# A change to a kernel

A Trainium2 kernel in raw Bass. Each change is traced through the code before it is run; then its result is given, and at the end why.

## The inputs

From the reference program:

~~~python
D_MODEL = 1024
BATCH = 1
SEQ = 256
DEPTH = 2
GRID_W = 64
CTX_LEN = 256
HEADS_A = 4
HD_A = 64
VD_A = 2 * HD_A
WIDTH_A = HEADS_A * VD_A
HEADS_B = 4
KV_HEADS_B = 2
REP_B = HEADS_B // KV_HEADS_B
HD_B = 64
WIDTH_B = HEADS_B * HD_B
WINDOW = 128
BLOCK = 128
CONV_CH = 256
CONV_K = 31
MIX_WIDTH = WIDTH_A + WIDTH_B + CONV_CH
SEG_QA = HEADS_A * 2 * HD_A
SEG_KA = HEADS_A * 2 * HD_A
SEG_VA = HEADS_A * VD_A
SEG_QB = HEADS_B * HD_B
SEG_KB = KV_HEADS_B * HD_B
SEG_VB = KV_HEADS_B * HD_B
SEG_UC = 2 * CONV_CH
IN_WIDTH = SEG_QA + SEG_KA + SEG_VA + SEG_QB + SEG_KB + SEG_VB + SEG_UC
SPLIT_POINTS = (SEG_QA,
                SEG_QA + SEG_KA,
                SEG_QA + SEG_KA + SEG_VA,
                SEG_QA + SEG_KA + SEG_VA + SEG_QB,
                SEG_QA + SEG_KA + SEG_VA + SEG_QB + SEG_KB,
                SEG_QA + SEG_KA + SEG_VA + SEG_QB + SEG_KB + SEG_VB)
N_EXPERTS = 16
N_GROUPS = 4
EXPERTS_PER_GROUP = N_EXPERTS // N_GROUPS
TOP_K = 2
def setup_inputs(seed: int = 0) -> dict:
    key = jax.random.key(seed)
    ks = jax.random.split(key, 24)
    D = D_MODEL
    def nrm(k, shape, s):
        return jax.random.normal(k, shape, jnp.float32) * s
    return {
        'x': nrm(ks[0], (BATCH, SEQ, D), 1.0),
        'c': nrm(ks[1], (BATCH, D), 1.0),
        'ctx': nrm(ks[2], (BATCH, CTX_LEN, D), 1.0),
        'c_ctx': nrm(ks[3], (D,), 1.0),
        'w_ada': nrm(ks[4], (DEPTH, D, 6 * D), 0.5 * D ** -0.5),
        'b_ada': nrm(ks[5], (DEPTH, 6 * D), 0.02),
        'g_mix': 1.0 + nrm(ks[6], (DEPTH, D), 0.05),
        'w_in': nrm(ks[7], (DEPTH, D, IN_WIDTH), D ** -0.5),
        'diff_lambda': nrm(ks[8], (DEPTH, 4, HD_A), 0.1),
        'diff_norm_g': 1.0 + nrm(ks[9], (DEPTH, VD_A), 0.05),
        'attn_sink': nrm(ks[10], (DEPTH, HEADS_B), 0.5),
        'conv_w': nrm(ks[11], (DEPTH, CONV_K, CONV_CH), CONV_K ** -0.5),
        'conv_b': nrm(ks[12], (DEPTH, CONV_CH), 0.02),
        'conv_ln_g': 1.0 + nrm(ks[13], (DEPTH, CONV_CH), 0.05),
        'conv_ln_b': nrm(ks[14], (DEPTH, CONV_CH), 0.02),
        'w_out': nrm(ks[15], (DEPTH, MIX_WIDTH, D), MIX_WIDTH ** -0.5),
        'g_ffn': 1.0 + nrm(ks[16], (DEPTH, D), 0.05),
        'router_w': nrm(ks[17], (D, N_EXPERTS), D ** -0.5),
        'router_bias': nrm(ks[18], (N_EXPERTS,), 0.01),
        'w1': nrm(ks[19], (DEPTH, N_EXPERTS, D, EXPERT_FF), D ** -0.5),
        'w3': nrm(ks[20], (DEPTH, N_EXPERTS, D, EXPERT_FF), D ** -0.5),
        'w2': nrm(ks[21], (DEPTH, N_EXPERTS, EXPERT_FF, D), EXPERT_FF ** -0.5),
        'g_final': 1.0 + nrm(ks[22], (D,), 0.05),
    }
def setup_inputs(seed=0):
    import zlib
    import numpy as np
    out = dict(_drawn_inputs(seed))
    spreads = {}
    factors = {'diff_lambda': 2.881,
     'attn_sink': 25.563,
     'conv_b': 6.345,
     'conv_ln_g': 3.389,
     'conv_ln_b': 8.0,
     'diff_norm_g': 3.422}
    for name, (base, spread) in spreads.items():
        noise = np.random.default_rng([zlib.crc32(name.encode()), seed]).standard_normal(out[name].shape)
        drawn = base * np.exp(spread * noise) if base else spread * noise
        out[name] = jnp.asarray(drawn.astype(out[name].dtype))
    for name, factor in factors.items():
        out[name] = (out[name] * factor).astype(out[name].dtype)
    return out
~~~

## The kernel

This version passes the check below. Parts that the changes do not touch are left out, as marked.

~~~python
import itertools
import math
from contextlib import ExitStack
import concourse.bass as bass
import numpy as np
from concourse import mybir
P = 128
D = 1024
KD = D // P
S_LAT = 256
S_CTX = 256
TOK = S_LAT + S_CTX
TILES = TOK // P
DEPTH = 2
GRID_W = 64
HD = 64
BLK_A, BLK_B = 4, 2
BLK = BLK_A + BLK_B
VW = 512 + 128
# ... lines 20 to 22 left out
E_N, E_G, E_F = 16, 4, 512
SLOT = 32
SLOT_BITS = SLOT.bit_length() - 1
NG = P // SLOT
NW = D // NG
NCF = E_F // P
BMAX = 2 * TOK // SLOT + E_N
CB = BMAX + 4
# ... lines 31 to 36 left out
CHUNK = 512
QUADS = 6 * D // CHUNK // 4
OUT_N = D // CHUNK
RING = 6
HT_HOME, AREA_HOME, SPLIT_HOME, SPARE_HOME, LATE_HOME = range(RING, RING + 5)
HOMES = RING + 5
DRAINED = 3
B_W13, B_W2, B_SUM = 2, 3, 4
LATE = (1, 1)
C_ID, C_TRI, C_ONE = 0, 128, 256
C_ROPE = 384
C_MASK = C_ROPE + 2 * 128
C_I16 = C_MASK + 2 * 256
# ... lines 50 to 57 left out
C_SINK = C_RB + E_N
C_ZERO = C_SINK + DEPTH * 4
C_W = C_ZERO + P
# ... lines 61 to 65 left out
def parameter_rows(inputs):
    rows = np.zeros((P, P + 256 + DEPTH * 4 * HD), np.float32)
# ... lines 68 to 112 left out
def bank_plan():
    uses, plan, turn = [0] * 8, {}, {}
    def put(key, banks=range(8), bank=None):
# ... lines 116 to 123 left out
        nq = TILES if l == 0 else 2
# ... lines 125 to 140 left out
        turn[tuple(range(8))] = 1 + l
# ... lines 142 to 203 left out
def ring_plan():
    uses, order, front, experts = [0] * HOMES, list(range(RING)), [], []
    for l in range(DEPTH):
# ... lines 207 to 212 left out
        turn = [order[(len(names) + n) % RING] for n in range(RING)]
# ... lines 214 to 217 left out
        row, last = [], {}
# ... lines 219 to 236 left out
    last = {j[0]: j for j in in_jobs(l)}
# ... lines 238 to 255 left out
def t_jobs(l):
    return [(n, m) for n, (_, u) in enumerate(units_of(l)) for m in range(1 if u < BLK_A else 2)]
# ... lines 258 to 263 left out
    nq = units[-1][0] + 1
# ... lines 265 to 301 left out
    nq = TILES if l == 0 else 2
# ... lines 303 to 306 left out
def hybrid_moe_kernel(nc, A):
# ... lines 308 to 311 left out
    with ctx:
        def sb(name, shape, dt=fp32):
            return ctx.enter_context(nc.sbuf_tensor(name, shape, dt))
        def sem(name):
            return ctx.enter_context(nc.semaphore(name))
# ... lines 317 to 320 left out
        XG = sb("XG", [P, TILES + 2, D])
        X = XG[:, 0:TILES]
        gate = XG[:, TILES:TILES + 2]
        cst = sb("cst", [P, C_W])
# ... lines 325 to 340 left out
        ss = sb("ss", [P, TILES])
        ms = sb("ms", [P, TILES])
        rstd = sb("rstd", [P, TILES])
# ... lines 344 to 352 left out
        AW = 2560 + 2 * 3072 + 1024 + 1144 + 1024 + 3840
        area = sb("area", [P, AW])
        at = [0]
        def cut(width, start=None):
            if start is not None:
                at[0] = start
            piece = area[:, at[0]:at[0] + width]
            at[0] += width
            assert at[0] <= AW, at[0]
            return piece
# ... lines 363 to 366 left out
        ZP_AT = at[0]
        zpad = cut(2 * 2 * (S_LAT + 2 * PADC)).rearrange("p (c s t) -> p c s t", c=2, s=2)
        acc = cut(2 * TOK).rearrange("p (c t) -> p c t", c=2)
        S1 = at[0]
# ... lines 371 to 373 left out
        O = [cut(BLK * P), area[:, ZP_AT:ZP_AT + BLK * P]]
# ... lines 375 to 390 left out
        rows_in = area[:, ROWS_AT:at[0]]
        late_rows = slice(P, at[0] - ROWS_AT)
        late_cst = slice(P, C_W)
# ... lines 394 to 399 stand in the diff
        RW = TILES * E_N
        e_s, e_b, e_t = (cut(RW).rearrange("p (t e) -> p t e", e=E_N) for _ in range(3))
# ... lines 402 to 427 left out
        TK = cut(CB)
# ... lines 429 to 437 left out
        oht = cut(S_LAT)
        G0 = [cut(NW) for _ in range(2)]
        ROWS0 = cut(S_LAT)
        ymx = cut(NW)
        ym = cut(2 * NW, max(at[0], 2 * D))
        of_cond = [cut(CB) for _ in range(2)]
        GB_AT = at[0]
# ... lines 445 to 454 stand in the diff
        U7_AT = HTR_AT - UNIT
        piece_step = HTR_AT - EX_AT
        assert EX_AT + UNIT // 2 <= U7_AT and HTR_AT + UNIT // 2 <= R_AT and EX_AT + 2 * piece_step <= AW
        assert EX_AT >= 2 * D and U7_AT >= 9 * D // 2
# ... lines 459 to 464 stand in the diff
        SQ[1], SQ[3] = YA[1], YB[3]
        ROWS1 = area[:, AW - UNIT // 2:AW - UNIT // 2 + S_LAT]
        assert YM_AT <= AW - UNIT // 2 and UNIT // 2 >= S_LAT + NW + D
        FFN0 = [area[:, c:c + 2 * D].rearrange("p (v d) -> p v d", v=2) for c in (7 * D, AW - 2 * D)]
        GAIN = [area[:, AW - CHUNK:AW], acc[:, 0, 0:CHUNK]]
        ps = ctx.enter_context(nc.psum_tensor("ps", [P, 8, CHUNK], fp32))
        modD = nc.dram_tensor("mod_rows", [DEPTH, 2, 6 * D], fp32).ap()
        h2D = [nc.dram_tensor(f"h2_rows_{l}", [routed(l), D], fp32).ap() for l in range(DEPTH)]
        yD = nc.dram_tensor("expert_rows", [2 * TOK, D], fp32).ap()
# ... lines 474 to 476 left out
        ring_free = sems("ring_free", HOMES)
# ... lines 478 to 486 left out
        phase = sem("phase")
# ... lines 488 to 514 left out
        gate2_in = sem("ffn_gate_in")
# ... lines 516 to 519 left out
        ss2 = sems("squares2", DEPTH)
        rs2 = sems("rstd2", DEPTH)
        h2_done = sems("h2_made", DEPTH)
        h2_out = sems("h2_stored", DEPTH)
# ... lines 524 to 529 left out
        sums_full = sem("token_sums_made")
# ... lines 531 to 536 left out
        w2_full = sems("w2_product", DEPTH)
        y_rdy = sems("y_copied", DEPTH)
        scat = sems("y_scattered", 2)
        dve_passed = sem("dve_waits_passed")
        y_zero = sem("latent_y_zeroed")
        y_in = sems("y_in", TILES)
        ya_in = sems("first_choice_y_in", TILES)
# ... lines 544 to 554 left out
        def bank(key):
            return ps[:, PLAN[key][0], :]
        def claim(pe, key):
            b, u = PLAN[key]
            if u:
                pe.wait_ge(evict[b], u)
        def made(ins, key):
            ins.then_inc(full[PLAN[key][0]], 1)
        def wait_made(e, key):
            b, u = PLAN[key]
            e.wait_ge(full[b], u + 1)
# ... lines 566 to 570 left out
        def barrier(e, n):
            e.drain().then_inc(phase, 1)
            e.wait_ge(phase, 4 * n)
        def hold(e, semaphore, value, passed):
            e.wait_ge(semaphore, value)
            e.sem_inc(passed, 1)
        def bar(l, k):
            return 2 * l + {2: 1, 5: 2, 6: 2}[k]
# ... lines 579 to 585 left out
        FRONT, EXPERTS = ring_plan()
        def feature(k, t):
            return HT[:, t // 2, k, t % 2 * P:(t % 2 + 1) * P]
        def pieces(l, x):
            def rows(piece):
# ... lines 591 to 604 left out
        def unit_row(l, n, row):
            for piece in pieces(l, EXPERTS[l][n][0]):
                if row < piece.shape[1]:
                    return piece[:, row]
                row -= piece.shape[1]
        def home(l, n):
            return EXPERTS[l][n][0]
        def landed(e, l, n):
            x, u = EXPERTS[l][n]
            before = sum(16 * len(pieces(m, x)) for m in range(l + 1) for y, _ in EXPERTS[m][:n + 1 if m == l else None] if y == x)
            e.wait_ge(ring_full[x], before + 16 * sum(y == x for m in range(l + 1) for y, _ in FRONT[m].values()))
# ... lines 616 to 621 left out
        def arrived(e, l, n):
            e.wait_ge(ring_full[slot(l, n)], 16 * (use(l, n) + 1))
# ... lines 624 to 630 stand in the diff
        out_v = A["out"].rearrange("b (t p) d -> p (b t) d", p=P)
        w_ada_v = A["w_ada"].rearrange("l (k p) n -> l p k n", p=P)
# ... lines 633 to 635 left out
        y_v = yD.rearrange("(k t p) d -> p t k d", k=2, p=P)
        block = ctx.enter_context(nc.Block())
        @block.sync
        def _(sp):
            def load(l, n, src):
                if use(l, n):
                    sp.wait_ge(ring_free[slot(l, n)], use(l, n))
                dst = unit_of_ada(slot(l, n)) if n[0] == "ada" else ring[:, slot(l, n)]
                sp.dma_start(dst, src).then_inc(ring_full[slot(l, n)], 16)
            sp.dma_start(X[:, 0:2], A["x"].rearrange("b (t p) d -> p (b t) d", p=P)).then_inc(x_in, 16)
            sp.dma_start(X[:, 2:4], A["ctx"].rearrange("b (t p) d -> p (b t) d", p=P)).then_inc(x_in, 16)
            for l in range(DEPTH):
                names = front_units(l)
# ... lines 649 to 661 stand in the diff
                    elif name[0] == "ada":
                        q, j = divmod(name[2], 4)
                        src = w_ada_v[name[1], :, 2 * j:2 * j + 2, q * 4 * CHUNK:(q + 1) * 4 * CHUNK]
                    elif name[0] == "out":
                        src = w_out_v[l, :, :, name[1] * CHUNK:(name[1] + 1) * CHUNK]
# ... lines 667 to 669 left out
                    if l and name == names[0]:
                        x, u = max((y for y in EXPERTS[0] if y[0] == LATE_HOME), key=lambda y: y[1])
                        sp.wait_ge(ring_free[x], u + 1)
                        sp.dma_start(cst[:, C_TRI:C_TRI + 2 * CHUNK], A["cst"][:, C_TRI:C_TRI + 2 * CHUNK]).then_inc(cst2_in, 16)
                    if l and name == names[1]:
                        x, u = max((y for y in EXPERTS[0] if y[0] == AREA_HOME), key=lambda y: y[1])
                        sp.wait_ge(ring_free[x], u + 1)
# ... lines 677 to 681 left out
                        for i in range(2):
                            sp.dma_start(YA[i], y_v[:, i, 0]).then_inc(ya_in[i], 16)
                            sp.dma_start(YB[i], y_v[:, i, 1]).then_inc(y_in[i], 16)
                    if l == 0 and name == ("half", 1, 1):
                        sp.dma_start(rows_in[:, late_rows], A["rows"][:, late_rows]).then_inc(par2_in, 16)
                        sp.dma_start(cst[:, late_cst], A["cst"][:, late_cst]).then_inc(cst2_in, 16)
                if l == 0:
                    zeros = A["cst"][:, C_ZERO:C_ZERO + P].unsqueeze(1).to_broadcast([P, D // P, P])
                    for i in range(2):
                        for k in range(2):
                            sp.dma_start(y_v[:, i, k].rearrange("p (a n) -> p a n", n=P), zeros).then_inc(y_zero, 16)
                held = {home(l, n): n for n in range(HOMES)}
# ... lines 694 to 700 left out
                if l:
                    ahead |= {(held[SPARE_HOME], 0), (held[AREA_HOME], 0)}
                    sp.wait_ge(ring_free[LATE_HOME], EXPERTS[l][held[LATE_HOME]][1])
                load_piece(held[LATE_HOME], 0)
                if l:
                    sp.wait_ge(phase, 4 * bar(l, 2))
                    for x in (HT_HOME, SPARE_HOME):
# ... lines 708 to 725 stand in the diff
                        load_piece(held[HT_HOME], 0)
                        sp.wait_ge(mod_out[0, 1], 64)
# ... lines 728 to 730 left out
                        wait_made(sp, ("O", l, len(t_jobs(l)) - 1))
                        load_ffn_rows(sp, l, 1)
                        for cnd in range(2):
                            for j in range(NG):
                                c0 = 5 * D + j * NW
                                sp.dma_start(G0[cnd][SLOT * j:SLOT * (j + 1)], modD[l, cnd:cnd + 1, c0:c0 + NW].broadcast_to([SLOT, NW])).then_inc(gate2_in, 16)
                        sp.dma_start(ROWS0, A["cst"][:, C_W:C_ALL]).then_inc(gate2_in, 16)
                    if first and x == HT_HOME:
                        sp.wait_ge(x_add[l], routed(l) // P)
                        if l:
                            for j in range(NG):
                                c0 = 5 * D + j * NW
                                sp.dma_start(G4[SLOT * j:SLOT * (j + 1)], modD[l, 0:1, c0:c0 + NW].broadcast_to([SLOT, NW])).then_inc(gate2_in, 16)
                            sp.dma_start(GFIN, A["g_final"].rearrange("(a n) -> a n", a=1).broadcast_to([P, D])).then_inc(fin_g, 16)
                            sp.dma_start(ROWS1, A["cst"][:, C_W:C_ALL]).then_inc(gate2_in, 16)
                    if first and x == LATE_HOME:
                        sp.wait_ge(oh_done[l], 1)
                    if first and (x == SPLIT_HOME or x == AREA_HOME and l == 0):
                        sp.wait_ge(pl_done, l + 1)
                        sp.wait_ge(h2_out[l], 16 * (routed(l) // P))
                        sp.wait_ge(xt_rdy[l], 1)
                        sp.wait_ge(gath[l][1], 16)
                    if first and x == SPARE_HOME and l == 0:
                        sp.wait_ge(h2_done[l], routed(l) // P)
                    if u:
                        sp.wait_ge(ring_free[x], u)
# ... lines 757 to 760 left out
            sp.dma_start(out_v[:, 1, 0:D // 2], X[:, 1, 0:D // 2]).then_inc(stored, 16)
        @block.gpsimd
        def _(pool):
# ... lines 764 to 775 left out
            def pass_barrier(n):
                pool.sem_inc(phase, 1)
                pool.wait_ge(phase, 4 * n)
# ... lines 779 to 800 left out
            for l in range(DEPTH):
# ... lines 802 to 866 left out
                if l == DEPTH - 1:
                    for r in range(2):
                        gather(PEEL + r, r, r)
                    made = pool.alloc_register("pool_gathers")
# ... lines 871 to 906 left out
        def _(act):
# ... lines 908 to 917 left out
            for l in range(DEPTH):
# ... lines 919 to 924 left out
                def modulated(q):
                    key = ("nT", l, q)
                    wait_made(act, key)
                    cnd, kk = q // 4, 2 * (q % 4)
# ... lines 929 to 967 left out
                for job in in_jobs(l):
# ... lines 969 to 979 left out
                    elif seg == "va":
                        wait_made(act, key)
                        taken(s.activation(V[:, t, 0:512], bank(key), ACT.Identity), key)
                        if t == 1:
                            act.wait_ge(ln_d, l + 1)
                            s.activation(G[:, :, 0:n_ln], acc[:, :, 0:n_ln], ACT.Square).then_inc(ln_sq, 1)
# ... lines 986 to 1010 left out
                barrier(act, bar(l, 2))
                units, tj = units_of(l), t_jobs(l)
                def exps(n):
# ... lines 1014 to 1020 left out
                    if u < BLK_A:
                        for m in range(2):
                            key = ("S", l, n, m)
                            taken(s.activation(PB[:, b, m, 0:kw], bank(key)[:, 0:kw], ACT.Exp, bias=nm[:, b, m:m + 1], scale=HD ** -0.5,
                                               accum_out=sums[:, b, m:m + 1]), key)
                    else:
                        for m in range(2):
# ... lines 1028 to 1030 left out
                            taken(s.activation(PB[:, b, m, 0:kw], bank(key)[:, 0:kw], ACT.Exp, bias=nm[:, b, m:m + 1], scale=HD ** -0.5,
                                               accum_out=sums[:, b, m:m + 1]), key)
                def copy_aT(k):
# ... lines 1034 to 1037 left out
                    if k >= 2:
                        wait_made(act, ("O", l, out_job(l, k - 2)))
                    taken(s.activation(aT[:, k % 2, 0:kw], bank(key)[:, 0:kw], ACT.Identity), key)
                def mixed(i):
                    cols = slice(i % 2 * P, (i % 2 + 1) * P)
                    wait_made(act, ("MA", l, i))
                    taken(s.activation(HT[:, i // 2, 0:4, cols], bank(("MA", l, i)).rearrange("p (b t) -> p b t", b=4), ACT.Identity,
                                       scale=NC[:, l, 4:5]), ("MA", l, i))
                exps(0)
# ... lines 1047 to 1053 stand in the diff
                        n, m = tj[st_[1]]
                        if n + 2 < len(units) and m == (0 if units[n][1] < BLK_A else 1):
                            exps(n + 2)
                    elif st_[0] == "M":
                        mixed(st_[1])
                for i in range(nq - 2):
# ... lines 1060 to 1066 stand in the diff
                    for h in range(2):
                        key = ("h2T", l, i, h)
# ... lines 1069 to 1083 left out
                if l == DEPTH - 1:
                    with act.Fori(0, blocks) as b:
                        act.wait_ge(w13_full[l], b + 1)
                        s.activation(sg, ps[:, B_W13, 0:P], ACT.Silu).then_inc(si_rdy[l], 1)
# ... lines 1088 to 1090 left out
                    act.dma_start(out_v[:, 0], X[:, 0]).then_inc(stored, 16)
                    act.wait_ge(fin_o, 4)
                    act.dma_start(out_v[:, 1, D // 2:D], X[:, 1, D // 2:D]).then_inc(stored, 16)
                    act.wait_ge(stored, 48)
                    barrier(act, bar(l, 6))
                    return
                with act.Fori(0, blocks) as b:
                    act.wait_ge(w13_full[l], b + 1)
                    s.activation(sg, ps[:, B_W13, 0:P], ACT.Silu).then_inc(si_rdy[l], 1)
# ... lines 1100 to 1105 stand in the diff
            wait_made(dve, ("c",))
            dve.wait_ge(setup, 1)
# ... lines 1108 to 1115 left out
            def late_parameters():
# ... lines 1117 to 1124 left out
                v.tensor_reduce(lamx[:], DLP, AX.X, ALU.add).then_inc(lam_sum, 1)
# ... lines 1126 to 1128 left out
            def mod_rows(key):
                n = MODS.index(key)
                wait_made(dve, ("ada",) + key)
# ... lines 1132 to 1134 left out
                taken(v.tensor_tensor(mst_of(key), bank(("ada",) + key), bias_of(n), ALU.add), ("ada",) + key)
# ... lines 1136 to 1175 left out
            def add_first(l, i):
                dve.wait_ge(ya_in[i], 16 * (l + 1))
                v.tensor_tensor(X[:, i], X[:, i], YA[i], ALU.add)
                dve.drain()
            def add_second(l, i):
                dve.wait_ge(y_in[i], 16 * (l + 1))
                return v.tensor_tensor(X[:, i], X[:, i], YB[i], ALU.add)
            def add_sums(l, i):
                x_ = X[:, i].rearrange("p (a n) -> p a n", a=NG)
                v.tensor_tensor(x_, x_, ps[:, B_SUM:B_SUM + NG, i * NW:(i + 1) * NW], ALU.add).then_inc(comb[l], 1)
# ... lines 1186 to 1193 left out
            for l in range(DEPTH):
# ... lines 1195 to 1198 left out
                def normed(t):
                    dve.wait_ge(rs_done, TILES * l + t + 1)
                    v.tensor_scalar(YS[:, t], X[:, t], rstd[:, t:t + 1], None, ALU.mult).then_inc(y_done, 1)
# ... lines 1202 to 1208 left out
                def modulated(q):
                    key = ("nT", l, q)
                    wait_made(dve, key)
                    cnd, kk = q // 4, 2 * (q % 4)
# ... lines 1213 to 1225 left out
                if l:
                    add_first(l - 1, 2)
# ... lines 1228 to 1233 stand in the diff
                    late_parameters()
                staged = [j for j in in_jobs(l) if is_staged(j)]
# ... lines 1236 to 1390 left out
                def take_o(k):
# ... lines 1392 to 1401 left out
                    if u == BLK_A - 1:
# ... lines 1403 to 1405 left out
                        v.tensor_reduce(ss4[:, i % 2], G[:, l].rearrange("p (h d) -> p h d", h=4), AX.X, ALU.add).then_inc(o_ss[l], 1)
# ... lines 1407 to 1410 left out
                def add_half(i, h):
                    cnd = i // 2
# ... lines 1413 to 1453 left out
                        ended = st_
                def make_h2(i):
# ... lines 1456 to 1464 stand in the diff
                    take_dense(ended)
                def scaled_logits(i):
# ... lines 1467 to 1608 left out
                v.tensor_tensor(XO[:, 0, 0:nq], XO[:, 0, 0:nq], XO[:, 1, 0:nq], ALU.add).then_inc(x0_oh, 1)
# ... lines 1610 to 1612 left out
                v.tensor_scalar(TS[:], bank(key)[:, 0:CB], float(NG), cst[:, C_Q:C_Q + 1], ALU.mult, ALU.add)
                taken(v.tensor_copy(TW[:], bank(key)[:, CB:2 * CB]), key)
                dve.drain()
                v.tensor_scalar(TG[:], TS[:], NG * NO_ROW + NG * routed(l) - 1, None, ALU.bitwise_and)
                dve.drain().then_inc(pl_done, 1)
# ... lines 1618 to 1626 stand in the diff
                    v.memset(oht, 0.0)
                    v.memset(ymx, 0.0)
                    dve.drain()
                    v.tensor_scalar(of_cond[0], TK, float(NG * S_LAT), None, ALU.is_lt)
                    v.tensor_scalar(of_cond[1], TK, float(NG * S_LAT), None, ALU.is_ge)
# ... lines 1632 to 1635 left out
                    dve.drain().then_inc(y_rdy[l], 1)
# ... lines 1637 to 1640 left out
                def copy_x(n):
                    if isinstance(n, int):
                        dve.wait_ge(gath[l][n % 2], 16 * ((n + 1) // 2))
                        at_ = n % 2 * NW
                    else:
                        hold(dve, gath[l][0], 16 * (n // 2), dve_passed)
                        hold(dve, gath[l][1], 16 * ((n + 1) // 2), dve_passed)
# ... lines 1648 to 1660 stand in the diff
                        dve.drain().then_inc(y_rdy[l], 1)
                        return
                    if isinstance(m, int):
                        if m >= 2:
                            dve.wait_ge(scat[m % 2], 16 * (m // 2))
                    else:
                        hold(dve, scat[0], 16 * (m // 2), dve_passed)
                        hold(dve, scat[1], 16 * ((m - 1) // 2), dve_passed)
                    dst = ym[:, bass.ds(m % 2 * NW, NW)]
                    if summed:
                        v.tensor_scalar(oht, ROWS0, TK[:, bass.ds(m, 1)], None, ALU.is_equal)
                        v.tensor_tensor(ymx, ps[:, B_W2, 0:NW], gb, ALU.mult)
                        v.tensor_tensor(dst, ps[:, B_W2, 0:NW], gb, ALU.mult)
                        dve.drain().then_inc(y_rdy[l], 1)
                        return
                    v.tensor_tensor(dst, ps[:, B_W2, 0:NW], gb, ALU.mult).then_inc(y_rdy[l], 1)
                def step(b, m=None):
# ... lines 1678 to 1692 stand in the diff
                dve.wait_ge(gate2_in, 16 * (2 * NG + 1) + 16 * (NG + 1) * l)
                for b in range(PEEL):
                    step(b)
                copied = dve.alloc_register(f"dve_blocks_{l}")
                dve.reg_mov(copied, PEEL - 1)
                if l < DEPTH - 1:
                    with dve.Fori(PEEL, last_at) as b:
                        step(b)
                        dve.reg_add(copied, copied, 1)
                    with dve.Fori(last_at, blocks) as b:
                        step(b, dve.snap(copied))
                        dve.reg_add(copied, copied, 1)
                else:
# ... lines 1706 to 1712 stand in the diff
                        add_sums(l, i)
                    dve.wait_ge(fin_g, 16)
                    for i in range(2):
                        dve.wait_ge(rs_done, TILES * DEPTH + i + 1)
                        for half in (slice(0, D // 2), slice(D // 2, D)):
                            v.scalar_tensor_tensor(X[:, i, half], X[:, i, half], rstd[:, i:i + 1], GFIN[:, half], ALU.mult, ALU.mult).then_inc(fin_o, 1)
                    barrier(dve, bar(l, 6))
                    return
                dve.drain().then_inc(y_rdy[l], 1)
                dve.drain().then_inc(phase, 1)
# ... lines 1723 to 1726 left out
                dve.wait_ge(sums_full, l + 1)
                for i in range(2):
                    add_sums(l, i)
# ... lines 1730 to 1736 stand in the diff
            def mm(out, lhsT, rhs, first, last_):
                return t_.matmul(out, lhsT, rhs, start=first, stop=last_)
            pe.wait_ge(cst_in, 16)
            pe.wait_ge(c_silu, 1)
            made(t_.transpose(bank(("c",))[:, 0:16], CRS[0:16, :], ident[0:16, 0:16]), ("c",))
# ... lines 1742 to 1751 left out
            def mod_columns(l):
                key = ("modc", l)
                pe.wait_ge(mod_sb, MODS.index((l, 0)) + 2)
# ... lines 1755 to 1758 left out
            def ffn_columns(l, q):
                key = ("modf", l, q)
                pe.wait_ge(mod_sb, MODS.index((l, q)) + 2)
# ... lines 1762 to 1772 left out
            def ada_part(l, q, k):
# ... lines 1774 to 1782 left out
                if k == KD - 1:
                    made(last, key)
                    pe.drain().then_inc(ring_free[x], 1)
                elif k % 2:
                    last.then_inc(ring_free[x], 1)
            def ada(l, q):
# ... lines 1789 to 1810 left out
            for l in range(DEPTH):
# ... lines 1812 to 1816 left out
                def columns_of(q):
# ... lines 1818 to 1821 left out
                    cnd, kk = q // 4, 2 * (q % 4)
# ... lines 1823 to 1953 left out
                for st_ in attention_steps(l):
# ... lines 1955 to 1965 left out
                    elif what == "S":
# ... lines 1967 to 1971 left out
                        for m in range(2):
                            rows = slice(64 * m, 64 * m + 64)
# ... lines 1974 to 2031 left out
                for st_ in route_steps(l):
                    if st_[0] == "W":
                        for k in range(KD):
                            out_part(*st_[1:], k)
                        pe.drain().then_inc(ring_free[slot(l, ("out", st_[2]))], 1)
                    elif st_[0] == "T":
# ... lines 2038 to 2043 stand in the diff
                out = bank(key)[:, 0:nq * E_N]
                mm(out, tri, MM[:, 0:nq].rearrange("p t e -> p (t e)"), True, False)
                pe.wait_ge(m_done, 2 * l + 2)
                mm(out, ones, PM[:, 0:nq].rearrange("p t e -> p (t e)"), False, True)
                made(mm(bank(key)[:, TILES * E_N:(TILES + 1) * E_N], ones, PM[:, nq], True, True), key)
# ... lines 2049 to 2051 left out
                for a in range(2 * nq):
                    if a % nq == 0:
                        pe.wait_ge(oh_done[l], 1 + a // nq)
                    last = mm(bank(key)[:, 0:2 * CB], PO[:, a], RH[:, a].rearrange("p w c -> p (w c)"), a == 0, a == 2 * nq - 1)
                made(last, key)
                key = ("x0", l)
                pe.wait_ge(x0_oh, l + 1)
# ... lines 2059 to 2089 stand in the diff
                def summed(e, down):
                    return l == DEPTH - 1 or e == E_N - 1 and down == e
                def step(e, down, arrive=False, free=(), release=None):
                    b = pe.snap(done)
# ... lines 2094 to 2096 left out
                    for k in range(KD):
# ... lines 2098 to 2101 left out
                        for j in range(NG):
                            last = mm(ps[SLOT * j:SLOT * (j + 1), B_W13, 0:NW], lhsT, unit_row(l, n, 2 * k_in + j // 2)[:, j % 2 * NW:(j % 2 + 1) * NW], k == 0, k == KD - 1)
                            if k * NG + j < len(free):
                                last.then_inc(ring_free[free[k * NG + j]], 1)
                    last.then_inc(w13_full[l], 1)
                    if down >= 0:
# ... lines 2108 to 2110 left out
                        if release is not None:
                            pe.drain().then_inc(ring_free[release], 1)
                    pe.reg_add(done, done, 1)
                for e in range(E_N):
                    free, release = [], None
                    if e:
                        free = [home(l, 3 * e - 3), home(l, 3 * e - 2)]
# ... lines 2118 to 2121 left out
                    blocks = pe.value_load(nb[0:1, e:e + 1], min_val=1, max_val=TOK // SLOT)
                    step(e, e - 1, True, free, release)
                    with pe.If(blocks > 1):
                        landed(pe, l, 3 * e + 2)
                        with pe.Fori(1, blocks):
# ... lines 2127 to 2140 stand in the diff
    from concourse.bass_utils import run_bass_kernel_spmd
    nc = bacc.Bacc("TRN2", target_bir_lowering=False, num_devices=1, dynamic_dma_scratch_size=4096)
    arrays, A = {}, {}
    for name in _NAMES:
        a = np.ascontiguousarray(inputs[name])
        arrays[f"in_{name}"] = a
        A[name] = nc.dram_tensor(f"in_{name}", a.shape, mybir.dt.from_np(a.dtype), kind="ExternalInput").ap()
    arrays["in_w13"] = up_weights(inputs)
    A["w13"] = nc.dram_tensor("in_w13", arrays["in_w13"].shape, mybir.dt.float32, kind="ExternalInput").ap()
    arrays["in_cst"] = constants(inputs)
    arrays["in_rows"] = parameter_rows(inputs)
    A["rows"] = nc.dram_tensor("in_rows", arrays["in_rows"].shape, mybir.dt.float32, kind="ExternalInput").ap()
    A["cst"] = nc.dram_tensor("in_cst", arrays["in_cst"].shape, mybir.dt.float32, kind="ExternalInput").ap()
    A["out"] = nc.dram_tensor("out", (1, S_LAT, D), mybir.dt.float32, kind="ExternalOutput").ap()
    hybrid_moe_kernel(nc, A)
    return run_bass_kernel_spmd(nc, [arrays], core_ids=[0]).results[0]["out"]
~~~

## The check

Each version is built for the chip and then run in the instruction-level simulator with its race detector on. The run must end, and the outputs must be finite and agree with the reference within bounds. A version can fail by a data race, a semaphore race, a deadlock, NaN or inf, wrong values, a read of memory that it has not written, or a refusal by the build. The simulator fills memory that was never written with NaN and refuses most reads of bytes that still belong to an earlier tile.

## Change 1, to the kernel above

~~~diff
--- before.py
+++ after.py
@@ -394,6 +394,10 @@
         DLP = cut(DEPTH * 2 * HD).rearrange("p (l a d) -> p l a d", l=DEPTH, a=2)
         H2 = cut(TILES * D, 3 * D).rearrange("p (t d) -> p t d", t=TILES)
         at[0] += 2 * D
+        H2_OF = [H2, area[:, 0:2 * D].rearrange("p (t d) -> p t d", t=2)]
+        SQ2_OF = [H2, area[:, S1:S1 + 2 * D].rearrange("p (t d) -> p t d", t=2)]
+        Q_AT = TILES * VW
+        ROWS_1 = area[:, Q_AT:Q_AT + 2 * D].rearrange("p (v d) -> p v d", v=2)
         HTR_AT = at[0]
         hTr = cut(2 * KD * P).rearrange("p (b k t) -> p b k t", b=2, k=KD)
         R_AT = at[0]
@@ -445,10 +449,10 @@
         gb = cut(NW)
         EX_AT = max(at[0], 2816)
         PO_OF, CO_OF, RH_OF = [], [], []
-        for start in (7 * D, 0):
-            PO_OF.append(cut(2 * TILES * P, start).rearrange("p (a s) -> p a s", s=P))
-            CO_OF.append(cut(2 * TILES * CB).rearrange("p (a c) -> p a c", c=CB))
-            RH_OF.append(cut(2 * TILES * 2 * CB).rearrange("p (a w c) -> p a w c", w=2, c=CB))
+        for start, nq in ((7 * D, TILES), (EX_AT, 2)):
+            PO_OF.append(cut(2 * nq * P, start).rearrange("p (a s) -> p a s", s=P))
+            CO_OF.append(cut(2 * nq * CB).rearrange("p (a c) -> p a c", c=CB))
+            RH_OF.append(cut(2 * nq * 2 * CB).rearrange("p (a w c) -> p a w c", w=2, c=CB))
         XO = cut(2 * TILES * SLOT, GB_AT).rearrange("p (k t s) -> p k t s", k=2, s=SLOT)
         assert at[0] <= EX_AT
         UNIT = KD * CHUNK
@@ -459,6 +463,8 @@
         YL = cut(TILES * D, U7_AT).rearrange("p (t d) -> p t d", t=TILES)
         YA = [YL[:, 0], YL[:, 1], gate[:, 0], gate[:, 1]]
         YB = [YL[:, 2], YL[:, 3], area[:, 7 * D // 2:9 * D // 2], area[:, HTR_AT + D:HTR_AT + 2 * D]]
+        oht_end, ym_end = G0[0], ym[:, NW:2 * NW]
+        B_END = 1
         GFIN = area[:, AW - NW - D:AW - NW]
         G4 = area[:, AW - NW:AW]
         SQ = [area[:, c:c + D] for c in range(HTR_AT, HTR_AT + TILES * D, D)]
@@ -624,7 +630,7 @@
         def mix_gate(l, cnd):
             return gate[:, cnd if l == 0 else 1]
         def ffn_rows(l, cnd):
-            return FFN0[cnd] if l == 0 else area[:, 0:2 * D].rearrange("p (v d) -> p v d", v=2)
+            return FFN0[cnd] if l == 0 else ROWS_1
         def load_ffn_rows(e, l, cnd):
             for v in range(2):
                 e.dma_start(ffn_rows(l, cnd)[:, v], modD[l, cnd:cnd + 1, (3 + v) * D:(4 + v) * D].broadcast_to([P, D])).then_inc(bc_in[l][cnd], 16)
@@ -649,13 +655,6 @@
                 if l == 0:
                     names.insert(2, names.pop(names.index(("uc",))))
                 for name in names:
-                    if l and name == ("ada", LATE[0], 4 * LATE[1] + 2):
-                        x, u = max((y for y in EXPERTS[0] if y[0] == SPARE_HOME), key=lambda y: y[1])
-                        sp.wait_ge(ring_free[x], u + 1)
-                        sp.wait_ge(phase, 4 * bar(l - 1, 5))
-                        for i in range(2, TILES):
-                            sp.dma_start(YA[i], y_v[:, i, 0]).then_inc(ya_in[i], 16)
-                            sp.dma_start(YB[i], y_v[:, i, 1]).then_inc(y_in[i], 16)
                     if name[0] == "half":
                         h, w = name[1:]
                         src = w_ada_v[0, :, :, w * D + h * CHUNK:w * D + (h + 1) * CHUNK]
@@ -708,18 +707,20 @@
                         sp.wait_ge(ring_free[x], EXPERTS[l][held[x]][1])
                     load_piece(held[HT_HOME], 1)
                     load_piece(held[SPARE_HOME], 0)
-                for n in range(3 * E_N):
+                turn = list(range(3 * E_N))
+                if l == 0:
+                    turn.insert(turn.index(held[LATE_HOME]), turn.pop(held[SPARE_HOME]))
+                for p, n in enumerate(turn):
                     x, u = EXPERTS[l][n]
                     first = n < HOMES
-                    if n >= RING:
-                        landed(sp, l, n - 2)
+                    if p >= RING:
+                        landed(sp, l, turn[p - 2])
                     if first and n == 4 and l:
                         wait_made(sp, ("S", l, len(units_of(l)) - 1, 1))
                         sp.wait_ge(ring_free[AREA_HOME], EXPERTS[l][held[AREA_HOME]][1])
                         load_piece(held[AREA_HOME], 0)
                         sp.wait_ge(mod_out[1, 1], 64)
                         sp.wait_ge(mod_out[1, 2], 64)
-                        wait_made(sp, ("O", l, len(t_jobs(l)) - 1))
                         load_ffn_rows(sp, l, 0)
                     if first and n == 4 and l == 0:
                         wait_made(sp, ("wo", l, 1, OUT_N - 1))
@@ -1047,7 +1048,7 @@
                 exps(1)
                 def second(i):
                     act.wait_ge(x_add[l], i + 1)
-                    s.activation(H2[:, i], X[:, i], ACT.Square, accum_out=ss[:, i:i + 1]).then_inc(ss2[l], 1)
+                    s.activation(SQ2_OF[l][:, i], X[:, i], ACT.Square, accum_out=ss[:, i:i + 1]).then_inc(ss2[l], 1)
                 for st_ in attention_steps(l):
                     if st_[0] == "T":
                         copy_aT(st_[1])
@@ -1060,7 +1061,7 @@
                     second(i)
                 def store_h2(i):
                     act.wait_ge(h2_done[l], i + 1)
-                    act.dma_start(h2D[l].rearrange("(t p) d -> t p d", p=P)[i], H2[:, i]).then_inc(h2_out[l], 16)
+                    act.dma_start(h2D[l].rearrange("(t p) d -> t p d", p=P)[i], H2_OF[l][:, i]).then_inc(h2_out[l], 16)
                 def columns(i):
                     if i >= 2:
                         wait_made(act, ("rt", l, i - 2))
@@ -1100,6 +1101,12 @@
                 act.drain().then_inc(phase, 1)
                 for i in range(2):
                     third(l, i)
+                x, u = max((y for y in EXPERTS[0] if y[0] == SPARE_HOME), key=lambda y: y[1])
+                act.wait_ge(ring_free[x], u + 1)
+                act.wait_ge(phase, 4 * bar(l, 5))
+                for i in range(2, TILES):
+                    act.dma_start(YA[i], y_v[:, i, 0]).then_inc(ya_in[i], 16)
+                    act.dma_start(YB[i], y_v[:, i, 1]).then_inc(y_in[i], 16)
         @block.vector
         def _(dve):
             v = nc.vector
@@ -1228,6 +1235,7 @@
                     add_second(l - 1, 2).then_inc(comb[l - 1], 1)
                     add_first(l - 1, 3)
                     add_second(l - 1, 3).then_inc(comb[l - 1], 1)
+                    dve.wait_ge(phase, 4 * bar(l - 1, 5))
                     normed(2)
                     normed(3)
                 if l == 0:
@@ -1456,9 +1464,9 @@
                     cnd = i // 2
                     dve.wait_ge(rs2[l], i + 1)
                     dve.wait_ge(bc_in[l][cnd], 32)
-                    v.scalar_tensor_tensor(H2[:, i], X[:, i], rstd[:, i:i + 1], ffn_rows(l, cnd)[:, 1], ALU.mult, ALU.mult)
+                    v.scalar_tensor_tensor(H2_OF[l][:, i], X[:, i], rstd[:, i:i + 1], ffn_rows(l, cnd)[:, 1], ALU.mult, ALU.mult)
                     dve.drain()
-                    v.tensor_tensor(H2[:, i], H2[:, i], ffn_rows(l, cnd)[:, 0], ALU.add).then_inc(h2_done[l], 1)
+                    v.tensor_tensor(H2_OF[l][:, i], H2_OF[l][:, i], ffn_rows(l, cnd)[:, 0], ALU.add).then_inc(h2_done[l], 1)
                 for i in range(nq - 2):
                     make_h2(i)
                 if ended:
@@ -1618,9 +1626,6 @@
                 dve.drain().then_inc(nb_ready, 1)
                 if l == DEPTH - 1:
                     v.tensor_copy(TK, TG[:])
-                    v.memset(oht, 0.0)
-                    v.memset(ym[:, 0:NW], 0.0)
-                    dve.drain().then_inc(y_rdy[l], 1)
                 def latent_columns():
                     v.tensor_copy(TK, TG[:])
                     v.tensor_scalar(gb[:, 0:CB], cst[:, C_COL:C_COL + CB], off[:, E_N - 1:E_N], -1.0, ALU.subtract, ALU.is_ge)
@@ -1648,13 +1653,19 @@
                         at_ = n % 2 * NW
                     v.tensor_copy(xs, xg[:, bass.ds(at_, NW)])
                     dve.drain().then_inc(xs_rdy[l], 1)
+                def last_rows(m):
+                    v.tensor_scalar(oht_end, ROWS1, TK[:, bass.ds(m, 1)], None, ALU.is_equal)
+                    hold(dve, w2_full[l], m + 1, dve_passed)
+                    v.tensor_tensor(ym_end, ps[:, B_END, 0:NW], G4, ALU.mult)
+                    dve.drain().then_inc(y_rdy[l], 1)
                 def copy_y(m, summed=False):
                     if l < DEPTH - 1:
                         v.tensor_scalar(gb, G0[0], of_cond[0][:, bass.ds(m, 1)], None, ALU.mult)
                         dve.drain()
                         v.scalar_tensor_tensor(gb, G0[1], of_cond[1][:, bass.ds(m, 1)], gb, ALU.mult, ALU.add)
                         dve.drain()
-                    hold(dve, w2_full[l], m + 1, dve_passed)
+                    if l < DEPTH - 1:
+                        hold(dve, w2_full[l], m + 1, dve_passed)
                     if l == DEPTH - 1:
                         v.tensor_scalar(oht, ROWS1, TK[:, bass.ds(m, 1)], None, ALU.is_equal)
                         v.tensor_tensor(ym[:, 0:NW], ps[:, B_W2, 0:NW], G4, ALU.mult)
@@ -1678,15 +1689,25 @@
                     turn_x(b + 1)
                     hold(dve, si_rdy[l], b + 1, dve_passed)
                     v.scalar_tensor_tensor(gg, sg, TW[:, bass.ds(b, 1)], ps[:, B_W13, P:2 * P], ALU.mult, ALU.mult).then_inc(g_rdy[l], 1)
-                    if not isinstance(b, int) or b:
+                    later = not isinstance(b, int) or b > 0
+                    if later and l == DEPTH - 1:
+                        hold(dve, w2_full[l], b, dve_passed)
+                    if later and l < DEPTH - 1:
                         copy_y(b - 1 if m is None else m, m is not None)
                     dve.drain()
                     v.transpose(gT, gg).then_inc(gt_rdy[l], 1)
+                    if later and l == DEPTH - 1:
+                        copy_y(b - 1 if m is None else m)
                     copy_x(b + 2)
                 wait_made(dve, ("x0", l))
+                dve.wait_ge(h2_out[l], 16 * nq)
                 taken(v.transpose(xT, bank(("x0", l))[:, 0:NW]), ("x0", l))
                 dve.drain().then_inc(xt_rdy[l], 1)
                 copy_x(1)
+                if l == DEPTH - 1:
+                    v.memset(oht, 0.0)
+                    v.memset(ym[:, 0:NW], 0.0)
+                    dve.drain().then_inc(y_rdy[l], 1)
                 if l < DEPTH - 1:
                     latent_columns()
                     last_at = dve.value_load(nb[0:1, E_N + 3:E_N + 4], min_val=E_N - 1, max_val=BMAX)
@@ -1706,7 +1727,10 @@
                     with dve.Fori(PEEL, blocks) as b:
                         step(b)
                         dve.reg_add(copied, copied, 1)
-                copy_y(dve.snap(copied), l < DEPTH - 1)
+                if l == DEPTH - 1:
+                    last_rows(dve.snap(copied))
+                else:
+                    copy_y(dve.snap(copied), True)
                 if l == DEPTH - 1:
                     dve.wait_ge(sums_full, l + 1)
                     for i in range(nq):
@@ -1730,7 +1754,6 @@
                 dve.drain()
                 for j in range(NG):
                     dve.sem_inc(evict[B_SUM + j], 1)
-                dve.wait_ge(phase, 4 * bar(l, 5))
         @block.tensor
         def _(pe):
             t_ = nc.tensor
@@ -2038,6 +2061,10 @@
                         columns(st_[1])
                     else:
                         logits(st_[1])
+                for j in range(NG):
+                    claim(pe, ("sum", l, j))
+                    rows = slice(SLOT * j, SLOT * (j + 1))
+                    made(mm(ps[:, B_SUM + j], cst[rows, C_ZERO:C_ZERO + P], cst[rows, C_I16:C_I16 + CHUNK], True, False), ("sum", l, j))
                 key = ("rk", l)
                 pe.wait_ge(m_done, 2 * l + 1)
                 claim(pe, key)
@@ -2059,31 +2086,32 @@
                 claim(pe, key)
                 for t in range(nq):
                     for j in range(NG):
-                        last = mm(bank(key)[SLOT * j:SLOT * (j + 1), 0:NW], XO[:, 0, t], H2[:, t, j * NW:(j + 1) * NW], t == 0, t == nq - 1)
+                        last = mm(bank(key)[SLOT * j:SLOT * (j + 1), 0:NW], XO[:, 0, t], H2_OF[l][:, t, j * NW:(j + 1) * NW], t == 0, t == nq - 1)
                 made(last, key)
-                for j in range(NG):
-                    claim(pe, ("sum", l, j))
-                    rows = slice(SLOT * j, SLOT * (j + 1))
-                    made(mm(ps[:, B_SUM + j], cst[rows, C_ZERO:C_ZERO + P], cst[rows, C_I16:C_I16 + CHUNK], True, False), ("sum", l, j))
                 def add_rows(b, stop=False):
                     pe.wait_ge(y_rdy[l], b)
                     for i in range(S_LAT // P):
                         for j in range(NG):
                             rows = slice(SLOT * j, SLOT * (j + 1))
-                            last = mm(ps[:, B_SUM + j, i * NW:(i + 1) * NW], oht[rows, i * P:(i + 1) * P], (ymx if l < DEPTH - 1 else ym)[rows, 0:NW], False, stop and i == S_LAT // P - 1)
+                            if l == DEPTH - 1:
+                                lhsT, rhs = (oht_end, ym_end) if stop else (oht, ym[:, 0:NW])
+                            else:
+                                lhsT, rhs = oht, ymx
+                            last = mm(ps[:, B_SUM + j, i * NW:(i + 1) * NW], lhsT[rows, i * P:(i + 1) * P], rhs[rows], False, stop and i == S_LAT // P - 1)
                     return last
                 pe.wait_ge(nb_ready, l + 1)
                 done = pe.alloc_register(f"pe_blocks_{l}")
                 pe.reg_mov(done, 0)
-                def w2_product(b, n, arrive=False, free=()):
+                def w2_product(b, n, arrive=False, free=(), bank_=B_W2):
                     pe.wait_ge(gt_rdy[l], b)
-                    pe.wait_ge(y_rdy[l], b)
+                    if bank_ == B_W2:
+                        pe.wait_ge(y_rdy[l], b)
                     if arrive:
                         landed(pe, l, n)
                     for k in range(NCF):
                         lhsT = gT[:, k * SLOT:(k + 1) * SLOT]
                         for j in range(NG):
-                            last = mm(ps[SLOT * j:SLOT * (j + 1), B_W2, 0:NW], lhsT, unit_row(l, n, 2 * k + j // 2)[:, j % 2 * NW:(j % 2 + 1) * NW], k == 0, k == NCF - 1)
+                            last = mm(ps[SLOT * j:SLOT * (j + 1), bank_, 0:NW], lhsT, unit_row(l, n, 2 * k + j // 2)[:, j % 2 * NW:(j % 2 + 1) * NW], k == 0, k == NCF - 1)
                             if k * NG + j < len(free):
                                 last.then_inc(ring_free[free[k * NG + j]], 1)
                     last.then_inc(w2_full[l], 1)
@@ -2127,14 +2155,17 @@
                             step(e, e)
                 b = pe.snap(done)
                 last_e = E_N - 1
-                add_rows(b)
-                w2_product(b, 3 * last_e + 2, True, [home(l, 3 * last_e), home(l, 3 * last_e + 1)] + ([] if l == DEPTH - 1 else [home(l, 3 * last_e - 1)]))
-                add_rows(b + 1, True).then_inc(sums_full, 1)
                 if l == DEPTH - 1:
+                    w2_product(b, 3 * last_e + 2, True, [home(l, 3 * last_e), home(l, 3 * last_e + 1)], B_END)
+                    add_rows(b)
+                    add_rows(b + 1, True).then_inc(sums_full, 1)
                     barrier(pe, bar(l, 6))
                 else:
+                    add_rows(b)
+                    w2_product(b, 3 * last_e + 2, True, [home(l, 3 * last_e), home(l, 3 * last_e + 1), home(l, 3 * last_e - 1)])
+                    add_rows(b + 1, True).then_inc(sums_full, 1)
                     pe.drain().then_inc(ring_free[home(l, 3 * last_e + 2)], 1)
-                    barrier(pe, bar(l, 5))
+                    pe.drain().then_inc(phase, 1)
 _NAMES = ["x", "c", "ctx", "c_ctx", "w_ada", "b_ada", "w_in", "w_out", "g_ffn", "w2", "g_final"]
 def kernel(**inputs):
     import concourse.bacc as bacc
~~~

### Trace

1. The hunks, in order.
- Layout: `H2_OF`, `SQ2_OF`, `ROWS_1` name area columns for layer 1. PO, CO and RH of layer 1 move from column 0 to `EX_AT`, with `nq` = 2. `oht_end`, `ym_end` and `B_END = 1` are new.
- `ffn_rows`: layer 1 reads `ROWS_1`.
- Sync: the YA/YB loads of tiles 2 and 3 leave this queue. `turn` reorders layer 0's SPARE unit. The last-O wait before layer 1's ffn rows goes.
- Scalar: squares go to `SQ2_OF`, the h2 store reads `H2_OF`, and the YA/YB loads arrive here.
- Vector: a `phase` wait moves, h2 is made in `H2_OF`, the oht/ym memsets move, `copy_y` moves after the transpose, and `last_rows` is new.
- Tensor: the zeroing of the sum banks moves up, `add_rows` takes end buffers, the last product goes to bank 1, and the layer-0 barrier becomes a bare increment.

2. `phase`: can a third-barrier increment meet the wait for 8 (`bar(0, 5)` = 2)? The tensor queue no longer waits at 8. Its next increment is at `bar(1, 2)`, after projections that need `normed(2)` and `normed(3)`. Those follow `dve.wait_ge(phase, 4 * bar(l - 1, 5))`. Scalar and the gpsimd queue wait for 8 themselves. No early increment is visible.

3. Moved YA/YB loads: scalar waits for SPARE's `ring_free` and for phase 8 after both `third` calls. Vector increments phase before it needs `ya_in[2]`, and tensor increments without waiting. No cycle. Tiles 0 and 1 use other `ya_in` elements, so counts stay at 16 per layer.

4. `turn`: the arguments of `insert` are evaluated left to right, so LATE's index is taken before the pop. With SPARE later than LATE, SPARE lands just before it. `landed(sp, l, turn[p - 2])` names a unit issued two trips earlier. SPARE's wait is `h2_done[0]`; the rows it needs are loaded in the n == 4 block. The order of homes is left out, so whether SPARE stays behind n == 4 is not shown.

5. `ROWS_1`: `Q_AT` = 4*640 = 2560, so it covers 2560:4608. The load follows `wait_made(sp, ("S", ...))` on the last score product, which matches a Q region of 3072 columns after V's 2560. `U7_AT` = 9*1024 - 4096 = 5120, so the unit there is clear of it. `HTR_AT` = 9216. Dropping the last-O wait is consistent, because V (0:2560) is no longer the destination.

6. Layer 1's PO/CO/RH: CB = 32 + 16 + 4 = 52. Widths are 512 + 208 + 416 = 1136 from `EX_AT`. `pe` reads `PO[:, a]` for a in 0..3, which is 2*nq. They lie over `ROWS_1`, whose last read is vector's add in `make_h2`, before the one-hots. SPLIT's load waits for `pl_done` and `xt_rdy`. This closes.

7. Sum banks: the zeroing is now claimed before `rk`, the placement product and `x0`. If any of those held banks 4 to 7 earlier in the plan, `claim` would wait for an eviction not yet possible. The plan lines are left out, so this stays unproved either way.

8. The block loop of layer 1. Step b holds `w2_full` at b, transposes gT, then `copy_y(b - 1)`. Trip 0 has no copy. Trip 1 needs w2_full 1; the product needs gt_rdy 1 and y_rdy 1, which the memset gives. A middle trip b needs y_rdy b, from the memset and copies 0..b-2, the last made in trip b-1. At the end, with N blocks, the bank-1 product needs gt_rdy N and no y_rdy. `add_rows(N)` needs y_rdy N, which is the memset plus copies 0..N-2. `last_rows(N - 1)` gives N+1. Counts agree.

9. Could `last_rows` overwrite what `add_rows(N)` still reads, since w2_full N now precedes it? It writes `oht_end` and `ym_end`, the first half of G0 and the second half of `ym`, while `add_rows(N)` reads `oht` and `ym[:, 0:NW]`. Disjoint. Bank 1 is written by tensor and then read by vector after w2_full, while `copy_y` reads bank 3. No PSUM collision under the Trainium skill's bank × quadrant rule.

10. `H2_OF[1]` = columns 0:2048. The memsets now follow `wait_made(dve, ("x0", l))` and the wait for `h2_out`, so they are safe. `v.tensor_copy(TK, TG[:])` stays before them. TK's offset depends on cuts left out, so whether it lies below 2048 is undecided.

11. `SQ2_OF[1]` = `S1` to `S1 + 2048`. Where is S1? `AW = 2560 + 2 * 3072 + 1024 + 1144 + 1024 + 3840` = 15736. zpad is the 1144 and acc is the 1024 after it, with `S1 = at[0]` right behind. With the terms cut in that order, S1 = 2560 + 6144 + 1024 + 1144 + 1024 = 11896. Four lines are left out before `ZP_AT`, so this reading rests on the sum's order. Tile 0's squares then take 11896:12920 and tile 1's take 12920:13944.

12. What else uses 12920:13944 then? `ROWS1 = area[:, AW - UNIT // 2:AW - UNIT // 2 + S_LAT]`: UNIT = 4096, so it is 13688:13944. That is the last 256 columns of tile 1's square output. `GFIN` (14456 on) and `G4` are clear.

13. Is the overlap ordered? Sync, at HT_HOME, runs `sp.wait_ge(x_add[l], routed(l) // P)`, that is x_add[1] ≥ 2, then issues G4, GFIN and `sp.dma_start(ROWS1, ...)`. Scalar's `second(1)` runs `act.wait_ge(x_add[l], i + 1)`, also x_add[1] ≥ 2, then writes the square. Both are released by the same value. Nothing printed makes sync wait for `ss2`, `rs2` or `h2_done` in this branch. The earlier n == 4 waits concern S and mod rows only. The old destination, `H2[:, 1]` = 4096:5120, did not touch ROWS1.

14. Could an earlier unit in sync's order supply an order? LATE waits for `oh_done[1]`, which comes after h2 and so after the squares. If LATE stood before HT the race would close, but then the x_add wait at HT would be redundant. The printed condition therefore suggests HT comes first. If the square lands last, ROWS1 holds squares and `last_rows` and `copy_y` compare against them.

15. Forecast: synchronisation counts and the end pipeline hold up. The fault found is two unordered writes to 13688:13944 in layer 1, the scalar square of tile 1 and the ROWS1 load. It is met before the layer-1 experts run. The bank plan and TK's place remain possible but unproved. A data race is expected, with reservation over the left-out cuts and unit order.

Verdict before the run: it fails with a data race (chance of passing: 36 in 100).

### Result

The version failed with a data race.

~~~text
RaceCondition: Single-core race (core 0)
WRITE(area) without proper synchronization with prior op WRITE(area) which is Activation instruction #311, but this WRITE is only synchronized with Activation instructions through #309. The current op is SDMA packets on HWDGE queue of SP (qSPDynamicHW) engines 0,1,2,3,4,5,6,7,8,9,10,11,12,13,14,15 (#145 on engine 0).
Prior Instruction I-1613 : ACT Activation wait:S[residual_added_1]>=2 out=[dt.float32@area_set+12920:[[15736, 128], [1, 1024]], dt.float32@ss_set+1:[[4, 128], [1, 1]]] in=[dt.float32@XG_set+1024:[[6144, 128], [1, 1024]], 0, 1, 0] func=ActivationFunctionType.Square  update:S[squares2_1]++1
Current Instruction I-371 :  SP DMACopy out=[dt.float32@area_set+13688:[[15736, 128], [1, 256]]] in=[dt.float32@in_cst_set+1669:[[1925, 128], [1, 256]]] queue=qSPDynamicHW mode=Copy oob_is_err=True cce_op=AluOpType.bypass single_packet=False ant_dge_precooked=True  update:S[ffn_gate_in]+=16
~~~

## Trying a fix

Step 13 found this. Instruction I-1613 is the square of tile 1, writing from column 12920; I-371 is the `ROWS1` load at 13688, counted by `gate2_in`. A repair must make sync wait for `ss2[1]` to reach 2, which the squares themselves increment, before that load.

~~~diff
--- before.py
+++ after.py
@@ -740,4 +740,5 @@
                         sp.wait_ge(x_add[l], routed(l) // P)
                         if l:
+                            sp.wait_ge(ss2[l], routed(l) // P)
                             for j in range(NG):
                                 c0 = 5 * D + j * NW
~~~

Each layer-1 square increments `ss2[1]` on completion, and there are two, so the wait for 2 puts both writes before `ROWS1`. The squares need only `x_add[1]`, already waited for by sync, so no cycle is visible. The columns and buffers stay as the change placed them. The remaining risk is a hidden fault, such as `TK` under `H2_OF[1]`, the bank order of the earlier zeroing, or another load over the new square columns. Chance of passing: 77 in 100.

The patched version passed the check.

The run confirms that `sp.wait_ge(ss2[l], routed(l) // P)` closes the race and brings no deadlock; the patched version was not run on a chip. It cures the fault and keeps the change's columns. It stands before the G4 and GFIN loads too, whose columns the squares do not overlap, so those loads also wait although they need not. Directly before the ROWS1 load it would order less. The try says that a repair must wait for `ss2[1]`; that is too strict. A wait for any later event that follows the completion of tile 1's square, or separate columns for the square and ROWS1, would also remove the race. The try also says that the squares need only `x_add[1]`; they need the earlier work of the scalar queue as well, and the run shows no deadlock from it.

## Why change 1 failed

The rule is that two writes to the same bytes, by two engines or by an engine and a DMA, need an order from the completion of one to the start of the other; a shared event that releases both gives none. The Trainium skill's overview calls unsynced concurrent access to the same memory a real hazard. Before the change the square went to `H2[:, 1]`, columns 4096 to 5120: separate columns protected ROWS1, not a wait. A chip could leave squares in ROWS1, which `last_rows` and `copy_y` compare with TK (not run).

The trace in hindsight. The forecast was right. Steps 11 to 13 decided it: where S1 lies, which columns the square and ROWS1 share, and the one `x_add` value that releases both.

One clause of step 13 is too narrow: it says that the n == 4 waits concern S and mod rows only, but layer 1's block also runs `sp.wait_ge(ring_free[AREA_HOME], ...)`. The race shows that this wait gives no order after the square, so the conclusion stands. Step 11 rested on the order of terms in `AW`, with cuts left out; the message confirms it. Step 14 inferred from a redundant wait that HT precedes LATE; the missing order in the message fits that.

Steps 4, 7 and 10 left the unit order, the bank plan and TK's place open on left-out lines. The patched version leaves all three as the change made them and passes, so they give no failure in the simulator there.

To carry over. When a scratch output is moved inside a shared area, compare its full column range with every other buffer in that area. For each overlap, check that the two accesses are ordered from the completion of one to the start of the other, by a wait for that completion or for an event that follows it, or, on one engine, by an explicit drain. A wait for the event that releases both is not enough.
